# A change to a kernel

A Trainium2 kernel in Tile. Each change is traced through the code before it is run; then its result is given, and at the end why.

## The inputs

From the reference program:

~~~python
D_MODEL = 1024
BATCH = 1
SEQ = 512
DEPTH = 2
ATTN_WIDTH = D_MODEL // 2
HEAD_DIM = 64
N_ATTN_HEADS = ATTN_WIDTH // HEAD_DIM
CONV_WIDTH = D_MODEL - ATTN_WIDTH
CONV_K = 3
DILATED_BRANCHES = ((128, 1), (512, 4), (2048, 16))
BLOCK = 128
D_FF = 2816
N_SUB = 3
N_MOD = 3
IN_COLS = 3 * ATTN_WIDTH + 3 * CONV_WIDTH
EPS = 1e-6
NEG = -1e30
kernel_name = "hymba_dilated_attn_shortconv_macaron"
_drawn_inputs = setup_inputs
def setup_inputs(seed: int = 0) -> dict:
    key = jax.random.key(seed)
    ks = jax.random.split(key, 14)
    D = D_MODEL
    nrm = jax.random.normal
    return {
        "x": nrm(ks[0], (BATCH, SEQ, D), jnp.float32),
        "c": nrm(ks[1], (BATCH, D), jnp.float32),
        "w_ada": nrm(ks[2], (DEPTH, D, N_SUB * N_MOD * D), jnp.float32) * (0.5 * D ** -0.5),
        "b_ada": nrm(ks[3], (DEPTH, N_SUB * N_MOD * D), jnp.float32) * 0.02,
        "norm_g": 1.0 + 0.02 * nrm(ks[4], (DEPTH, N_SUB, D), jnp.float32),
        "w_in": nrm(ks[5], (DEPTH, D, IN_COLS), jnp.float32) * D ** -0.5,
        "q_norm_g": 1.0 + 0.02 * nrm(ks[6], (DEPTH, HEAD_DIM), jnp.float32),
        "k_norm_g": 1.0 + 0.02 * nrm(ks[7], (DEPTH, HEAD_DIM), jnp.float32),
        "conv_w": nrm(ks[8], (DEPTH, CONV_K, CONV_WIDTH), jnp.float32) * CONV_K ** -0.5,
        "conv_b": nrm(ks[9], (DEPTH, CONV_WIDTH), jnp.float32) * 0.02,
        "w_out": nrm(ks[10], (DEPTH, D, D), jnp.float32) * D ** -0.5,
        "ffn_w1": nrm(ks[11], (DEPTH, 2, D, 2 * D_FF), jnp.float32) * D ** -0.5,
        "ffn_w2": nrm(ks[12], (DEPTH, 2, D_FF, D), jnp.float32) * D_FF ** -0.5,
    }
def setup_inputs(seed=0):
    import zlib
    import numpy as np
    out = dict(_drawn_inputs(seed))
    spreads = {}
    factors = {'norm_g': 3.993, 'q_norm_g': 34.151, 'k_norm_g': 34.321, 'conv_b': 29.23}
    for name, (base, spread) in spreads.items():
        noise = np.random.default_rng([zlib.crc32(name.encode()), seed]).standard_normal(out[name].shape)
        drawn = base * np.exp(spread * noise) if base else spread * noise
        out[name] = __import__('jax').numpy.asarray(drawn.astype(out[name].dtype))
    for name, factor in factors.items():
        out[name] = (out[name] * factor).astype(out[name].dtype)
    return out
~~~

## The kernel

This version passes the check below.

~~~python
import math
from contextlib import ExitStack, nullcontext
import numpy as np
import concourse.bass as bass
import concourse.tile as tile
from concourse import mybir
from concourse._compat import with_exitstack
F32 = mybir.dt.float32
F32R = mybir.dt.float32r
BF16 = mybir.dt.bfloat16
I32 = mybir.dt.int32
AF = mybir.ActivationFunctionType
ALU = mybir.AluOpType
AX = mybir.AxisListType
D = 1024
S = 512
DEPTH = 2
KD = D // 128
HEADS = 8
HD = 64
DFF = 2816
NF = DFF // 128
EPS = 1e-6
NEG = -1e30
NP = NF // 2
PARTS = ((0, 4), (4, 4), (8, 3))
MIXER = (("heads", 0), ("heads", 1), ("conv", 0), ("heads", 2), ("heads", 3), ("conv", 1), ("conv", 2), ("conv", 3))
SUMMED = 1536
ROOTED = 2560
DRAINED = 3328
PACE = 768
LATER = 2048
EARLY = 128
AHEAD = 2
LOADED = 2
SUMS = 2
MOVING = {2: 0, 1: 1, 3: 2, 5: 3, 7: 4, 6: 5, 4: 6, 11: 1, 12: 0, 13: 1, 14: 0, 21: 6, 22: 2, 23: 6, 24: 2}
SPLIT = 3
HALVES = (slice(0, 256), slice(256, 512))
def _units(t):
    for l in range(DEPTH):
        for s in range(3):
            if s == 1:
                for kind, n in MIXER:
                    if kind == "heads":
                        for u in range(4):
                            yield ("qkv", l, n, u), t["w_qkv"][l, n, u], 768
                    else:
                        for c in (2, 1, 0):
                            yield ("gcu", l, n, c), t["w_gcu"][l, n, c], D
                for j in range(KD):
                    yield ("out", l, j), t["w_out"][l, j], D
                continue
            which = s // 2
            for group in _ffn_order():
                for u in group:
                    if u[0] == "part":
                        p = u[1]
                        for j in range(KD):
                            src = t["w2a"][l, which, p, j] if p < 2 else t["w2b"][l, which, j]
                            yield ("w2", l, which, p, j), src, 2 * PARTS[p][1] * 128
                    elif u[1] < 20:
                        yield ("w1", l, which, *u), t["w1"][l, which, u[0]], D
def _ffn_order():
    order = [[(0, 11), (0, 12)], [(0, 13), (0, 14)], [(0, 21), (0, 22)], [(0, 23), (0, 24)], [(1, 1), (1, 2)]]
    ends = [p0 + n - 1 for p0, n in PARTS]
    for n in range(1, NP - 2):
        order += [[(n, 5)], [(n, 6)]]
        if n - 1 in ends:
            order += [[("part", ends.index(n - 1))]]
        order += [[u] for u in ((n + 1, 1), (n, 7), (n + 1, 2), (n, 4), (n, 3))]
    n, m = NP - 2, NP - 1
    order += [[u] for u in ((n, 5), (n, 6), (m, 1), (n, 7), (m, 2), (m, 5), (m, 6), (n, 4), (m, 7), (n, 3), (m, 4),
                            (m, 3))]
    return order + [[("part", len(PARTS) - 1)]]
@with_exitstack
def trunk(ctx: ExitStack, tc: tile.TileContext, t: dict):
    nc = tc.nc
    PSUM = bass.MemoryType.PSUM
    base = ctx.enter_context(tc.tile_pool(name="base", bufs=1))
    wp = ctx.enter_context(tc.tile_pool(name="wp", bufs=1))
    tmp = ctx.enter_context(tc.tile_pool(name="tmp", bufs=1))
    psum = ctx.enter_context(tc.tile_pool(name="psum", bufs=1, space=PSUM))
    def acc_bank():
        return psum.tile([128, 512], F32, name="acc", tag="acc", bufs=6)
    def tp_bank(dt=F32):
        return psum.tile([128, 512], dt, name="tp", tag="tp", bufs=2)
    s_bank = acc_bank
    def half_kb(name):
        return tmp.tile([128, S], F32, name=name, tag="ev", bufs=8)
    def sums():
        return tmp.tile([128, S], F32, name="ssq", tag="ssq", bufs=1)
    cb = base.tile([128, D], F32, name="cb")
    x = [base.tile([128, S], F32, name=f"x{j}") for j in range(KD)]
    par = base.tile([128, t["par"].shape[1]], F32, name="par")
    b_ada = par[:, 0:144].rearrange("p (l s m j) -> p l s m j", l=DEPTH, s=3, m=3)
    norm_g = par[:, 144:192].rearrange("p (l s j) -> p l s j", l=DEPTH, s=3)
    conv_w = par[:, 192:216].rearrange("p (l j k) -> p l j k", l=DEPTH, j=4)
    conv_b = par[:, 216:224].rearrange("p (l j) -> p l j", l=DEPTH)
    ident = base.tile([128, 128], F32, name="ident")
    mask = base.tile([128, 512], F32, name="mask")
    identr = base.tile([128, 128], F32R, name="identr")
    ones = base.tile([128, 1], F32, name="ones")
    nc.vector.memset(ones, 1.0)
    row = base.tile([1, 128], F32, name="row")
    nc.vector.memset(row, 1.0)
    qkg = base.tile([128, DEPTH, 4, HD], F32, name="qkg")
    def late_constants():
        nc.sync.dma_start(mask, t["mask"])
        nc.sync.dma_start(qkg.rearrange("p l q h -> p (l q h)"), t["qkg"].to_broadcast([128, DEPTH * 4 * HD]))
        nc.vector.tensor_copy(identr, ident)
        for l in range(DEPTH):
            nc.vector.tensor_scalar(qkg[:, l, 0:2], qkg[:, l, 0:2], HD ** -0.5, None, op0=ALU.mult)
    def raw_tile():
        return wp.tile([128, 1024], F32, name="raw", tag="raw", bufs=5)
    def load(src, n=1024):
        raw = raw_tile()[:, :n]
        nc.sync.dma_start(raw, src)
        return raw
    def halves(key, raw, n=1024):
        pool, bufs = place.get(key, (wp, 4))
        hi = pool.tile([128, 1024], F32R, name="whi", tag="whi", bufs=bufs)[:, :n]
        lo = pool.tile([128, 1024], F32R, name="wlo", tag="wlo", bufs=bufs)[:, :n]
        nc.scalar.activation(hi, raw, AF.Copy)
        nc.vector.tensor_tensor(out=lo, in0=raw, in1=hi.bitcast(F32), op=ALU.subtract)
        return hi, lo
    order = list(_units(t))
    loaded, fetched = {}, []
    blocks = {}
    sum_pool = []
    def add_block(out, src):
        nc.gpsimd.dma_start(out, src, accum_op=ALU.add)
    def load_unit(key, src, n):
        if key[0] != "w1":
            return load(src, n)
        b11, b12, b21, b22 = (src[b] for b in range(4))
        pair, which = key[:4], key[4]
        if which > 10:
            return load(src[which - 11])
        b = blocks.setdefault(pair, {})
        if which == 1:
            b[11] = sum_pool[0].tile([128, 1024], F32, name="left", tag="left", bufs=3)
            nc.sync.dma_start(b[11], b11)
            return b[11]
        if which == 5:
            b["sum"] = sum_pool[0].tile([128, 1024], F32, name="sum", tag="sum", bufs=2)
            nc.sync.dma_start(b["sum"], b21)
            add_block(b["sum"], b22)
            return b["sum"]
        if which == 2:
            b[12] = load(b12)
            return b[12]
        return load(b22) if which == 4 else None
    def split_unit(key, raw, src, n):
        if key[0] != "w1" or key[4] > 10:
            return halves(key, raw, n)
        pair, which = key[:4], key[4]
        b = blocks[pair]
        if which == 6:
            raw = b.pop("sum")
        elif which == 7:
            raw = b.pop(11)
        elif which == 3:
            raw = blocks.pop(pair)[12]
        out = halves(key, raw)
        if which == 1:
            nc.scalar.activation(raw, raw, AF.Copy, scale=-1.0)
        elif which == 5:
            nc.vector.tensor_tensor(out=raw, in0=raw, in1=b[11], op=ALU.add)
            add_block(b[11], src[2])
        elif which == 6:
            nc.vector.tensor_tensor(out=b[12], in0=b[12], in1=raw, op=ALU.subtract)
        return out
    place = {}
    lead = [AHEAD, LOADED, SUMS]
    hold = [len(order)]
    def fetch(upto):
        for i in range(min(upto + lead[1] + lead[2], len(order))):
            key, src, n = order[i]
            if i not in loaded and (i < upto + lead[1] or key[0] == "w1" and key[4] == 5):
                loaded[i] = load_unit(key, src, n)
        for i in range(len(fetched), min(upto, hold[0])):
            key, src, n = order[i]
            fetched.append(split_unit(key, loaded[i], src, n))
            loaded[i] = None
    used = [0]
    def weights(*key):
        i = used[0]
        used[0] += 1
        assert order[i][0] == key, (order[i][0], key)
        fetch(i + 1 + lead[0])
        return fetched[i]
    steps = []
    def after(columns, step):
        steps.append([columns, step])
    def tick(columns):
        if steps:
            steps[0][0] -= columns
            while steps and steps[0][0] <= 0:
                over, step = steps.pop(0)
                step()
                if steps:
                    steps[0][0] += over
    def flush():
        while steps:
            steps.pop(0)[1]()
    def bulk(out, a, b, first, last):
        product(out, a, b, first, last)
        tick(out.shape[-1])
    def product(out, a, b, first, last):
        nc.tensor.matmul(out, a[0], b[0], start=first, stop=False)
        nc.tensor.matmul(out, a[0], b[1], start=False, stop=False)
        nc.tensor.matmul(out, a[1], b[0], start=False, stop=last)
    def shared_bulk(out, a, b, first):
        for i, (p, q) in enumerate(((a[0], b[0]), (a[0], b[1]), (a[1], b[0]))):
            nc.tensor.matmul(out, p, q, start=first and i == 0, stop=i == 2, skip_group_check=True)
        tick(out.shape[-1])
    mods = {}
    def mod_tile(l, s):
        raw = base.tile([128, 3, KD], F32, name=f"mod{l}{s}")
        fin = base.tile([128, 3, KD], F32, name=f"fin{l}{s}")
        mods[l, s] = raw, fin
        return raw, fin
    def ada_load(l, s, m, j):
        w = wp.tile([128, D], F32, name="ada", tag="ada", bufs=2)
        nc.sync.dma_start(w, t["w_ada"][l, (s * 3 + m) * KD + j])
        return w
    def ada_job(w, l, s, m, j):
        raw, _ = mods[l, s]
        nc.vector.scalar_tensor_tensor(w, w, 1.0, cb, op0=ALU.mult, op1=ALU.mult,
                                       accum_out=raw[:, m, j:j + 1])
    def ada_norm(l, s, j):
        raw, fin = mods[l, s]
        nc.vector.tensor_tensor(out=fin[:, 0:2, j], in0=raw[:, 0:2, j], in1=b_ada[:, l, s, 0:2, j], op=ALU.add)
        nc.vector.scalar_tensor_tensor(fin[:, 1, j], fin[:, 1, j], 1.0, norm_g[:, l, s, j],
                                       op0=ALU.add, op1=ALU.mult)
    def ada_gate(l, s):
        raw, fin = mods[l, s]
        nc.vector.tensor_tensor(out=fin[:, 2], in0=raw[:, 2], in1=b_ada[:, l, s, 2], op=ALU.add)
        if s != 1:
            nc.vector.tensor_scalar(fin[:, 2], fin[:, 2], 0.5, None, op0=ALU.mult)
    jobs = []
    ended = []
    ready = []
    def next_job(n=1):
        for _ in range(n):
            if jobs:
                fetch_job(2)
                f, args = jobs.pop(0)
                w = ready.pop(0)
                with tc.issue_after(ended[0].ins) if ended else nullcontext():
                    f(*w, *args)
    def fetch_job(n):
        for f, args in jobs[len(ready):n]:
            ready.append([ada_load(*args)] if f is ada_job else [])
    def later(l, s):
        def gate(l, s):
            for j in range(KD):
                jobs.append((ada_job, (l, s, 2, j)))
            jobs.append((ada_gate, (l, s)))
        def norm(l, s):
            mod_tile(l, s)
            for j in range(KD):
                for m in range(2):
                    jobs.append((ada_job, (l, s, m, j)))
            jobs.append((ada_norm, (l, s, slice(0, KD))))
        if s == 0:
            gate(l, 0 if l == 0 else 1)
            if l == 0:
                norm(l, 1)
                gate(l, 1)
            norm(l, 2)
            if l > 0:
                gate(l, 2)
        elif l + 1 < DEPTH:
            gate(l, 2)
            norm(l + 1, 0)
            gate(l + 1, 0)
            norm(l + 1, 1)
    def rsqrt(ss, n, inv):
        def small(dt=F32):
            return tmp.tile([128, 8], dt, name="sm", tag="sm", bufs=24)[:, :n]
        def product(p, q):
            o = small()
            nc.vector.tensor_tensor(out=o, in0=p, in1=q, op=ALU.mult)
            return o
        def line(p, k, c, dt=F32):
            o = small(dt)
            nc.vector.tensor_scalar(o, p, k, c, op0=ALU.mult, op1=ALU.add)
            return o
        def joined(p, c, q, op):
            o = small()
            nc.vector.scalar_tensor_tensor(o, p, c, q, op0=op, op1=ALU.mult)
            return o
        a = line(ss, inv, EPS)
        y = line(a.bitcast(I32), -0.5, float(0x5F1FFFF9), I32).bitcast(F32)
        k = 0.703952253
        y = joined(joined(product(y, y), -k, a, ALU.mult), k * 2.38924456, y, ALU.add)
        e = product(product(y, y), a)
        return joined(product(line(e, 0.375, -1.25), e), 1.875, y, ALU.add)
    def squares(acc, j, cols):
        if j == 0:
            nc.scalar.activation(acc[:, cols], x[j][:, cols], AF.Square)
            return
        sq = half_kb("sq")[:, :cols.stop - cols.start]
        nc.scalar.activation(sq, x[j][:, cols], AF.Square)
        nc.vector.tensor_tensor(out=acc[:, cols], in0=acc[:, cols], in1=sq, op=ALU.add)
    def inv_rms(acc, n):
        ss = tp_bank()
        for i in range(n):
            nc.tensor.matmul(ss[:, i:i + 1], acc[:, i * 128:(i + 1) * 128], ones, start=(i == 0), stop=(i == n - 1),
                             skip_group_check=True)
        return rsqrt(ss[:, 0:n], n, 1.0 / D)
    def spread(r, rb=None):
        n = r.shape[-1]
        rb = tp_bank() if rb is None else rb
        for i in range(n):
            nc.tensor.transpose(rb[:, i * 128:(i + 1) * 128], r[:, i:i + 1].to_broadcast([128, 128]), ident)
        return rb[:, :n * 128]
    def new_h():
        two = [base.tile([128, 14 * S], F32R, name="h", tag="h", bufs=2) for _ in range(2)]
        return [two[k // 2][:, k % 2 * 7 * S:(k % 2 + 1) * 7 * S] for k in range(KD // 2)] + two
    def plain(h):
        hh = [h[k // 2][:, k % 2 * 1024:k % 2 * 1024 + 512] for k in range(KD)]
        hl = [h[k // 2][:, k % 2 * 1024 + 512:k % 2 * 1024 + 1024] for k in range(KD)]
        return hh, hl
    def moving(h, k, which):
        o = MOVING[which] * 512
        return h[k][:, o:o + 256], h[k][:, o + 256:o + 512]
    def scaled(z, l, s, rb, cols, j):
        nc.vector.scalar_tensor_tensor(z, x[j][:, cols], mods[l, s][1][:, 1, j:j + 1], rb, op0=ALU.mult, op1=ALU.mult)
    def shifted(hi, lo, l, s, z, j):
        shift = mods[l, s][1][:, 0, j:j + 1]
        nc.scalar.activation(hi, z, AF.Identity, bias=shift)
        nc.vector.scalar_tensor_tensor(lo, z, shift, hi.bitcast(F32), op0=ALU.add, op1=ALU.subtract)
    def modulate(h, l, s, rb, cols, j):
        hh, hl = plain(h)
        z = half_kb("z")[:, :cols.stop - cols.start]
        scaled(z, l, s, rb, cols, j)
        shifted(hh[j][:, cols], hl[j][:, cols], l, s, z, j)
    class Blocks:
        def __init__(self, l, s, h, pool, first):
            self.l, self.s, self.h, self.pool = l, s, h, pool
            self.first = [v.rearrange("p (k i n) -> p k i n", k=2, i=2) for v in first]
            self.late = {}
            self.made = set()
        def shift(self, out, z, j):
            nc.scalar.activation(out, z, AF.Identity, bias=mods[self.l, self.s][1][:, 0, j:j + 1])
        def early(self, rb, k):
            z = half_kb("z").rearrange("p (i n) -> p i n", i=2)
            v = self.first[k // 2][:, k % 2]
            for i, j in enumerate((2 * k + 1, 2 * k)):
                scaled(z[:, i], self.l, self.s, rb, HALVES[0], j)
                self.shift(v[:, i], z[:, i], j)
            to = self.h[k][:, 0:1024].rearrange("p (c i n) -> p c i n", c=2, i=2)
            split(to[:, :, 0], to[:, :, 1], v)
        def put(self, two, which, v):
            o = MOVING[which] * 512
            to = self.h[KD // 2 + two].rearrange("p (k c) -> p k c", k=2)[:, :, o:o + 512]
            split(to[:, :, 0:256], to[:, :, 256:512], v)
        def combine(self, out, a, b):
            nc.vector.tensor_tensor(out=out, in0=a, in1=b, op=ALU.subtract)
        def second(self, rb, two):
            b12, b22 = [self.pool.tile([128, S], F32, name="tv", tag="tv", bufs=4)
                        .rearrange("p (k n) -> p k n", k=2) for _ in range(2)]
            for i, v in enumerate((b12, b22)):
                for k in range(2):
                    j = 4 * two + 2 * k + i
                    scaled(v[:, k], self.l, self.s, rb, HALVES[1], j)
                    self.shift(v[:, k], v[:, k], j)
                self.put(two, 21 + i, v)
            self.late[two] = b12, b22, half_kb("t").rearrange("p (k n) -> p k n", k=2)
            self.made.update((p, two) for p in (21, 22, 23, 24, 3))
        def t1(self, two):
            b12, b22, t = self.late[two]
            self.combine(t, b12, self.first[two][:, :, 1])
            self.put(two, 5, t)
            self.made.add((5, two))
        def t2(self, two):
            b12, b22, t = self.late[two]
            self.combine(t, b22, t)
            self.put(two, 6, t)
            self.made.add((6, two))
        def t3(self, two):
            b12, b22, t = self.late[two]
            self.combine(b12, b12, b22)
            self.put(two, 7, b12)
            self.made.add((7, two))
        def t4(self, two):
            b12, b22, t = self.late[two]
            self.combine(t, self.first[two][:, :, 0], t)
            self.put(two, 4, t)
            self.made.add((4, two))
    def split(hi, lo, v):
        nc.scalar.activation(hi, v, AF.Copy)
        return nc.vector.tensor_tensor(out=lo, in0=v, in1=hi.bitcast(F32), op=ALU.subtract)
    class Tail:
        blocks = []
        def __init__(self, l, s):
            self.l, self.s = l, s
            self.nl, self.ns = (l, s + 1) if s < 2 else (l + 1, 0)
            self.last = self.nl == DEPTH
            if not self.last:
                self.acc = sums()
        def add(self, j, ps, cols, done):
            gate = mods[self.l, self.s][1][:, 2, j:j + 1]
            nc.vector.scalar_tensor_tensor(x[j][:, cols], ps, gate, x[j][:, cols], op0=ALU.mult, op1=ALU.add)
            if done and self.last:
                nc.sync.dma_start(t["out"][j][:, cols], x[j][:, cols])
            elif done:
                squares(self.acc, j, cols)
        def run(self, ks, key, done, pool=None, side_by_side=0, late=None, then=None):
            ws = {}
            n = len(ks) + (late is not None)
            def products(ps, j, cols, which):
                for i in which:
                    a = [w[:, i * 128:(i + 1) * 128] for w in ws[j]]
                    bulk(ps, a, [v[:, cols] for v in ks[i]], i == 0, i == n - 1)
            def part(j, cols):
                ps = acc_bank()[:, :cols.stop - cols.start]
                products(ps, j, cols, range(n))
                self.add(j, ps, cols, done)
            full = KD - SPLIT if done else KD
            j0 = 0
            if side_by_side:
                banks = [acc_bank() for _ in range(2)]
                for j in range(2):
                    ws[j] = weights(*key, j)
                    products(banks[j], j, slice(0, S), range(n - side_by_side))
                if late:
                    ks.append(late())
                for j in range(2):
                    products(banks[j], j, slice(0, S), range(n - side_by_side, n))
                    self.add(j, banks[j], slice(0, S), done)
                if then:
                    then()
                j0 = 2
            for j in range(j0, full):
                if not done:
                    next_job()
                ws[j] = weights(*key, j)
                part(j, slice(0, S))
                if not done and j < KD - 1:
                    next_job()
            if full == KD:
                return None
            for j in range(full, KD):
                ws[j] = weights(*key, j)
            fetch(used[0] + (4 if key[0] == "out" else 4 - SPLIT))
            h = blocks = None
            if not self.last:
                h = new_h()
                blocks = Blocks(self.nl, self.ns, h, *pool()) if self.ns != 1 else None
            def norm(cols):
                r = []
                after(SUMMED, lambda: r.append(inv_rms(self.acc[:, cols], 2)))
                after(SUMMED if blocks and cols.start else ROOTED, lambda: r.append(spread(r[0])))
                return r
            def change(half, r):
                for j in range(KD):
                    after(EARLY, lambda j=j: modulate(h, self.nl, self.ns, r[1], HALVES[half], j))
            r = None
            for cols in HALVES:
                for j in range(full, KD):
                    part(j, cols)
                if self.last:
                    continue
                flush()
                r = norm(cols)
                if cols.start:
                    continue
                if blocks:
                    for k in range(KD // 2):
                        after(EARLY, lambda k=k, r=r: blocks.early(r[1], k))
                else:
                    change(0, r)
            if blocks:
                self.blocks[:] = [blocks]
                for two in range(2):
                    after(EARLY, lambda two=two: blocks.second(r[1], two))
                for step in (blocks.t1, blocks.t2, blocks.t3):
                    for two in range(2):
                        after(LATER, lambda step=step, two=two: step(two))
            elif not self.last:
                change(1, r)
            return h
    def evacuation(l, which, hid_pool):
        banks, sums_of = {}, {}
        hid = {}
        waiting = []
        def opened():
            while waiting:
                in_halves(*waiting.pop(0))
        def silu(v):
            nc.scalar.activation(v, v, AF.Silu)
        def added(n, i, bank):
            v = sums_of[n, i]
            nc.vector.tensor_tensor(out=v, in0=bank, in1=v, op=ALU.add)
            return v
        def copied(n, i):
            sums_of[n, i] = half_kb("ev")
            nc.scalar.activation(sums_of[n, i], banks[n, "a"], AF.Copy)
        def hidden(n, half, gate, up):
            v = half_kb("hid")
            nc.vector.tensor_tensor(out=v, in0=up, in1=gate, op=ALU.mult)
            if hid_pool:
                in_halves(n, half, v)
            else:
                waiting.append((n, half, v))
        def in_halves(n, half, v):
            if n not in hid:
                hp = hid_pool[0]
                hid[n] = [hp.tile([128, 2, S], F32R, name=m, tag=m, bufs=PARTS[0][1]) for m in ("hidh", "hidl")]
            a, b = [z[:, :, HALVES[half]] for z in hid[n]]
            ended[:] = [split(a, b, v.rearrange("p (f n) -> p f n", f=2))]
        def done(n, p):
            if p == 1:
                copied(n, 1)
            elif p == 2:
                silu(added(n, 1, banks.pop((n, "b"))))
            elif p == 6:
                copied(n, 2)
            elif p == 7:
                copied(n, 3)
                added(n, 3, banks[n, "c"])
            elif p == 4:
                hidden(n, 0, sums_of.pop((n, 1)), banks.pop((n, "a")))
            elif p == 3:
                gate = added(n, 2, banks.pop((n, "c")))
                silu(gate)
                hidden(n, 1, gate, sums_of.pop((n, 3)))
                sums_of.pop((n, 2))
            elif p in (12, 22):
                sums_of[n, p] = half_kb("ev")
                nc.scalar.activation(sums_of[n, p], banks.pop((n, BANKS[p])), AF.Silu)
            elif p in (14, 24):
                hidden(n, p // 20, sums_of.pop((n, p - 2)), banks.pop((n, BANKS[p])))
        return banks, done, hid, opened
    BANKS = {1: "a", 6: "a", 7: "a", 4: "a", 2: "b", 5: "c", 3: "c",
             11: 11, 12: 11, 13: 21, 14: 21, 21: 12, 22: 12, 23: 22, 24: 22}
    kept = {}
    class Feed:
        def __init__(self, l, which, h, group, banks):
            self.h, self.group, self.banks = h, group, banks
            self.opened = set()
            self.ws = []
            for n, p in group:
                if p == 11:
                    hold[0] = used[0] + 4
                self.ws.append(kept.pop(p) if p > 20 else weights("w1", l, which, n, p))
                if 10 < p < 20:
                    kept[p + 10] = self.ws[-1]
                if p in (1, 2, 5, 11, 13, 21, 23):
                    banks[n, BANKS[p]] = acc_bank()
                    self.opened.add((n, p))
        def step(self, k):
            for (n, p), w in zip(self.group, self.ws):
                while (2 < p < 10 or p > 20) and (p, k // 2) not in Tail.blocks[0].made:
                    steps.pop(0)[1]()
                for f in range(2):
                    o = (f * 4 + k) * 128
                    shared_bulk(self.banks[n, BANKS[p]][:, f * 256:f * 256 + 256], [v[:, o:o + 128] for v in w],
                                moving(self.h, k, p), (n, p) in self.opened and k == f == 0)
    def feed(l, which, h, group, banks, done):
        f = Feed(l, which, h, group, banks)
        for k in range(KD // 2):
            f.step(k)
        for n, p in group:
            done(n, p)
        if group[-1][1] > 20:
            release(group[-1][1] == 24)
    def release(last):
        if last:
            hold[0] = len(order)
            for two in range(2):
                after(LATER, lambda two=two: Tail.blocks[0].t4(two))
        else:
            hold[0] += 2
        fetch(used[0] + (AHEAD if last else 2))
    def ffn(l, s, h, carried, groups=()):
        which = s // 2
        tail = Tail(l, s)
        later(l, s)
        pool = []
        banks, done, hid, opened = evacuation(l, which, pool)
        todo = _ffn_order()
        if groups:
            todo = todo[groups[1]:]
            groups[0](banks, done)
        while todo[0][0] != (1, 4):
            feed(l, which, h, todo.pop(0), banks, done)
        flush()
        carried.close()
        stack = ExitStack()
        pool.append(stack.enter_context(tc.tile_pool(name="hid", bufs=1)))
        opened()
        for at, group in enumerate(todo):
            if group[0][0] != "part":
                feed(l, which, h, group, banks, done)
                if group[0][1] in (7, 3):
                    left = len(jobs) - (2 * KD - 1) * sum(g[0][0] == "part" and g[0][1] < len(PARTS) - 1 for g in todo[at:])
                    places = sum(g[0][1] in (7, 3) for g in todo[at:])
                    next_job(max(0, -(-left // places)))
                continue
            p = group[0][1]
            p0, np = PARTS[p]
            ks = [[z[:, f] for z in hid[n]] for n in range(p0, p0 + np) for f in range(2)]
            def room():
                hp = pool[0]
                return (stack.enter_context(tc.tile_pool(name="next", bufs=1)),
                        [hp.tile([128, D], F32, name="hva", tag=m, bufs=PARTS[0][1]) for m in ("hidh", "hidl")])
            out = tail.run(ks, ("w2", l, which, p), p == len(PARTS) - 1, room, 2 if p == len(PARTS) - 1 else 0)
        assert not jobs, len(jobs)
        return out, stack
    def mixer(l, s, h):
        hh, hl = plain(h)
        spare = [z[:, 4 * S:] for z in h[:KD // 2]]
        turns = {"v": 0, "abb": 0}
        def spare_part(name, n):
            i = turns[name]
            turns[name] = (i + 1) % (12 if name == "v" else 6)
            per = 3 * S // n
            return spare[i // per + (0 if name == "v" else 2)][:, i % per * n:i % per * n + n]
        tail = Tail(l, s)
        mix = ExitStack()
        mp = mix.enter_context(tc.tile_pool(name="mix", bufs=1))
        finished = set()
        y = {}
        def project(g):
            ws = [weights("qkv", l, g, u) for u in range(4)]
            qk, v = [], []
            for pair in ((0, 1), (2, 3)):
                if g == 0 and pair[0]:
                    flush()
                banks = [acc_bank()[:, :384] for _ in pair]
                for k in range(KD):
                    o = (k % 2) * 384
                    for b, ps in zip(pair, banks):
                        tb = slice(b * 128, (b + 1) * 128)
                        bulk(ps, (hh[k][:, tb], hl[k][:, tb]), [w[:, o:o + 384] for w in ws[k // 2]],
                             k == 0, k == KD - 1)
                ss = tmp.tile([128, 8], F32, name="sm", tag="sm", bufs=24)
                raw = []
                for i, ps in enumerate(banks):
                    sq = mp.tile([128, 256], F32, name="qq", tag="qq", bufs=2)
                    nc.scalar.activation(sq, ps[:, 0:256], AF.Square)
                    nc.vector.reduce_sum(ss[:, 4 * i:4 * i + 4], sq.rearrange("p (a h) -> p a h", h=HD), axis=AX.X)
                    vt = spare_part("v", 256).rearrange("p (i m h) -> p i m h", i=2, m=2)
                    split(vt[:, :, 0], vt[:, :, 1], ps[:, 256:384].rearrange("p (i h) -> p i h", h=HD))
                    v.append(vt)
                    qn = mp.tile([128, 256], F32, name="qn", tag="qn", bufs=3).rearrange("p (a h) -> p a h", h=HD)
                    nc.vector.tensor_tensor(out=qn, in0=ps[:, 0:256].rearrange("p (a h) -> p a h", h=HD),
                                            in1=qkg[:, l], op=ALU.mult)
                    raw.append(qn)
                r = rsqrt(ss, 8, 1.0 / HD)
                for i, qn in enumerate(raw):
                    nc.vector.tensor_tensor(out=qn, in0=qn, op=ALU.mult,
                                            in1=r[:, 4 * i:4 * i + 4, None].to_broadcast([128, 4, HD]))
                    qt = mp.tile([128, 6, 2, HD], F32R, name="qk", tag="qk", bufs=4)
                    split(qt[:, 0:2, 0], qt[:, 0:2, 1], qn[:, 0:2])
                    split(qt[:, 2:4], qt[:, 4:6], qn[:, 2:4, None, :].to_broadcast([128, 2, 2, HD]))
                    qk.append(qt)
            return qk, v
        def attend(g, qk, v):
            y[g] = mp.tile([128, S], F32, name="ya", tag="y", bufs=8)
            stacks = [[None] * 3 for _ in range(2)]
            probs, moved = {}, {}
            def lift(i, n):
                stacks[i][n] = stack(qk, i + 2 * n)
            def soften(b, i):
                probs[b, i] = softmax(b, stacks[i])
            def turn(b, i):
                half = b // 2
                if b % 2 == 0:
                    moved[half, i] = [mp.tile([128, 4, 256], F32R, name=n, tag=n, bufs=2) for n in ("ph", "pl")]
                    for z in moved[half, i]:
                        nc.gpsimd.memset(z[:, 2 * half + 1, 0:128].bitcast(F32), 0.0)
                p = probs.pop((b, i))
                pt = tp_bank()
                for c in range(b + 1):
                    nc.tensor.transpose(pt[:, c * 128:(c + 1) * 128], p[:, c * 128:(c + 1) * 128], ident)
                hi, lo = [z[:, 0:b + 1, (b % 2) * 128:(b % 2 + 1) * 128] for z in moved[half, i]]
                split(hi, lo, pt[:, :(b + 1) * 128].rearrange("p (c n) -> p c n", n=128))
            def weigh(half, i):
                ps = s_bank()[:, :256]
                n = 2 * half + 2
                for c in range(n):
                    for m, z in enumerate(moved[half, i]):
                        nc.tensor.matmul(ps, v[c][:, i], z[:, c], start=c == m == 0, stop=c == n - 1 and m == 1)
                rows, others = slice(64 * i, 64 * i + 64), slice(64 - 64 * i, 128 - 64 * i)
                out = y[g][rows, HALVES[half]]
                nc.scalar.activation(out, ps[others], AF.Copy)
                nc.vector.tensor_tensor(out=out, in0=ps[rows], in1=out, op=ALU.add)
            todo = [(lift, i, n) for n in range(3) for i in range(2)]
            todo += [(soften, b, i) for b in range(2) for i in range(2)]
            todo += [(turn, 0, 0), (turn, 0, 1), (soften, 2, 0), (turn, 1, 0), (soften, 2, 1), (turn, 1, 1),
                     (soften, 3, 0), (weigh, 0, 0), (soften, 3, 1), (weigh, 0, 1)]
            todo += [(turn, b, i) for b in (2, 3) for i in range(2)]
            todo += [(weigh, 1, i) for i in range(2)]
            for n, (f, *args) in enumerate(todo):
                after(PACE if n else DRAINED, lambda f=f, args=args: f(*args))
            after(0, lambda: finished.add(g))
        def stack(qk, c):
            ps = tp_bank(F32R)
            for b in range(4):
                nc.tensor.transpose(ps[:, b * 128:(b + 1) * 128], qk[b][:, c], identr)
            st = spare_part("abb", S)
            nc.scalar.activation(st, ps.bitcast(F32), AF.Copy)
            return st
        def softmax(b, stacks):
            a, b1, b2 = stacks
            w = (b + 1) * 128
            n = max(w, 256)
            ps = s_bank()
            nc.tensor.matmul(ps[:, :n], a[:, b * 128:w], b1[:, :n], start=True, stop=False)
            nc.tensor.matmul(ps[:, :n], a[:, b * 128:w], b2[:, :n], start=False, stop=True)
            p = half_kb("p")[:, :w]
            m = tmp.tile([128, 8], F32, name="sm", tag="sm", bufs=24)
            nc.vector.tensor_tensor_reduce(out=p, in0=ps[:, :w], in1=mask[:, 512 - w:], scale=-1.0,
                                           scalar=3.0e38, op0=ALU.add, op1=ALU.min, accum_out=m[:, 0:1])
            nc.scalar.activation(p, p, AF.Exp, bias=m[:, 0:1], scale=-1.0, accum_out=m[:, 1:2])
            nc.vector.reciprocal(m[:, 2:3], m[:, 1:2])
            nc.vector.tensor_scalar(p, p, m[:, 2:3], None, op0=ALU.mult)
            return p
        def conv(j):
            ps = [None] * 3
            for c in (2, 1, 0):
                w = weights("gcu", l, j, c)
                p = acc_bank()
                for k in range(KD):
                    bulk(p, [v[:, k * 128:(k + 1) * 128] for v in w], (hh[k], hl[k]), k == 0, k == KD - 1)
                ps[c] = p
            gb, gc, u = ps
            cu = mp.tile([128, S + 2], F32, name="cu", tag="cu", bufs=1)
            nc.gpsimd.memset(cu[:, 0:2], 0.0)
            nc.scalar.activation(cu[:, 2:], u, AF.Copy)
            nc.vector.tensor_tensor(out=cu[:, 2:], in0=gc, in1=cu[:, 2:], op=ALU.mult)
            yt = mp.tile([128, S], F32, name="yc", tag="y", bufs=8)
            cw = conv_w[:, l, j]
            nc.scalar.activation(yt, cu[:, 2:], AF.Identity, bias=conv_b[:, l, j:j + 1], scale=cw[:, 2:3])
            nc.vector.scalar_tensor_tensor(yt, cu[:, 1:S + 1], cw[:, 1:2], yt, op0=ALU.mult, op1=ALU.add)
            nc.vector.scalar_tensor_tensor(yt, cu[:, 0:S], cw[:, 0:1], yt, op0=ALU.mult, op1=ALU.add)
            nc.vector.tensor_tensor(out=yt, in0=gb, in1=yt, op=ALU.mult)
            y[4 + j] = yt
        for kind, n in MIXER:
            if kind == "heads":
                attend(n, *project(n))
            else:
                conv(n)
        while finished < {0, 1, 2}:
            steps.pop(0)[1]()
        ks = []
        yh, yl = hh, hl
        yh[0], yl[0] = [tmp.tile([128, S], F32R, name="y0", tag="ev", bufs=8) for _ in range(2)]
        def halved(i, k):
            split(yh[i], yl[i], y[k])
            return yh[i], yl[i]
        for i, k in enumerate((4, 5, 6, 7, 0, 1, 2)):
            ks.append(halved(i, k))
        stack = ExitStack()
        op = []
        def last_heads():
            flush()
            return halved(KD - 1, 3)
        def room():
            mix.close()
            open_sums()
            op.append(stack.enter_context(tc.tile_pool(name="out", bufs=1)))
            for j in range(KD - SPLIT, KD):
                place["out", l, j] = op[0], SPLIT
        return tail.run(ks, ("out", l), True, lambda: (op[0], first_tiles(op[0])), 1, last_heads, room), stack
    def first_tiles(pool):
        return [pool.tile([128, D], F32, name="hva", tag="hva", bufs=2) for _ in range(2)]
    def open_sums():
        sum_stack.append(ExitStack())
        sum_pool[:] = [sum_stack[0].enter_context(tc.tile_pool(name="sum", bufs=1))]
    sum_stack = []
    mod_tile(0, 0)
    open_sums()
    stack = ExitStack()
    sp = stack.enter_context(tc.tile_pool(name="start", bufs=1))
    ada = []
    def load_ada():
        ada.append(sp.tile([128, 2, D], F32, name="ada", tag="ada", bufs=3))
        nc.sync.dma_start(ada[-1], t["w_ada"][0, 0:2 * KD].rearrange("(m j) p n -> j p m n", m=2)[len(ada) - 1])
    c = [half_kb("c")[0:1] for _ in range(2)]
    for half in range(2):
        nc.sync.dma_start(c[half], t["c"][:, half * 512:half * 512 + 512])
    load_ada()
    for j in range(KD):
        nc.sync.dma_start(x[j], t["xT"][j])
        if j == 3:
            nc.sync.dma_start(ident, t["ident"])
            nc.sync.dma_start(par, t["par"])
    load_ada()
    lead[:] = 0, 0, 0
    fetch(4)
    for half in range(2):
        ps = acc_bank()
        cols = slice(half * 512, half * 512 + 512)
        nc.tensor.matmul(ps, row, c[half], start=True, stop=True)
        nc.scalar.activation(cb[:, cols], ps, AF.Silu)
    for m in range(2):
        ada_job(ada[0][:, m], 0, 0, m, 0)
    acc = sums()
    for j in range(KD):
        squares(acc, j, slice(0, S))
    load_ada()
    load_ada()
    rb = spread(inv_rms(acc, 4), acc_bank())
    h = new_h()
    first = Blocks(0, 0, h, sp, first_tiles(sp))
    Tail.blocks[:] = [first]
    def side_by_side(banks, done):
        plain_groups = _ffn_order()[:4]
        feeds = [Feed(0, 0, h, sum(plain_groups[i:i + 2], []), banks) for i in (0, 2)]
        for k in range(KD // 2):
            for j in (2 * k, 2 * k + 1):
                for m in range(2) if j else ():
                    ada_job(ada[j][:, m], 0, 0, m, j)
                if j and len(ada) < KD:
                    load_ada()
            ada_norm(0, 0, slice(2 * k, 2 * k + 2))
            first.early(rb[:, 0:256], k)
            feeds[0].step(k)
            if k % 2:
                first.second(rb[:, 256:512], k // 2)
                feeds[1].step(k - 1)
                feeds[1].step(k)
        lead[:] = AHEAD, LOADED, SUMS
        for step in (first.t1, first.t2, first.t3):
            for two in range(2):
                after(LATER, lambda step=step, two=two: step(two))
        for group in plain_groups:
            for n, p in group:
                done(n, p)
        release(True)
        late_constants()
    groups = (side_by_side, 4)
    for l in range(DEPTH):
        for s in range(3):
            if s == 1:
                stack.close()
                sum_stack.pop().close()
                h, stack = mixer(l, s, h)
            else:
                h, stack = ffn(l, s, h, stack, groups)
                groups = ()
    stack.close()
    sum_stack.pop().close()
def _mask():
    p = np.arange(128)[:, None]
    s = np.arange(512)[None, :]
    dist = 384 + p - s
    n = np.zeros((128, 512), np.int64)
    for window, dilation in ((128, 1), (512, 4), (2048, 16)):
        n += (dist >= 0) & (dist <= window) & (dist % dilation == 0)
    return np.where(n > 0, np.log(np.maximum(n, 1)), NEG).astype(np.float32)
def _laid_out(inp):
    c = np.ascontiguousarray
    a = {k: np.asarray(v) for k, v in inp.items()}
    out = {}
    out["c"] = c(a["c"].reshape(1, D))
    out["xT"] = c(a["x"][0].T.reshape(KD, 128, S))
    out["w_ada"] = c(a["w_ada"].transpose(0, 2, 1).reshape(DEPTH, 72, 128, D))
    out["par"] = c(np.concatenate([
        a["b_ada"].reshape(DEPTH * 72, 128).T,
        a["norm_g"].reshape(DEPTH * 3 * KD, 128).T,
        a["conv_w"].reshape(DEPTH, 3, 4, 128).transpose(3, 0, 2, 1).reshape(128, 24),
        a["conv_b"].reshape(DEPTH * 4, 128).T], axis=1))
    out["ident"] = np.eye(128, dtype=np.float32)
    out["mask"] = _mask()
    q, k = a["q_norm_g"], a["k_norm_g"]
    out["qkg"] = c(np.stack([q, q, k, k], axis=1).reshape(1, DEPTH * 4 * HD))
    w = a["w_in"]
    qkv = w[:, :, :1536].reshape(DEPTH, 4, 2, 128, 3, 4, 128)
    out["w_qkv"] = c(qkv.transpose(0, 5, 1, 3, 2, 4, 6).reshape(DEPTH, 4, 4, 128, 768))
    gcu = w[:, :, 1536:].reshape(DEPTH, KD, 128, 3, 4, 128)
    out["w_gcu"] = c(gcu.transpose(0, 4, 3, 2, 1, 5).reshape(DEPTH, 4, 3, 128, D))
    wo = a["w_out"].reshape(DEPTH, KD, 128, KD, 128)
    wo = np.concatenate([wo[:, 4:], wo[:, :4]], axis=1)
    out["w_out"] = c(wo.transpose(0, 3, 2, 1, 4).reshape(DEPTH, KD, 128, D))
    w1 = a["ffn_w1"].reshape(DEPTH, 2, KD // 2, 2, 128, 2, NP, 2, 128)
    out["w1"] = c(w1.transpose(0, 1, 6, 5, 3, 4, 7, 2, 8).reshape(DEPTH, 2, NP, 4, 128, D))
    w2 = a["ffn_w2"].reshape(DEPTH, 2, NF, 128, KD, 128)
    wa = w2[:, :, :16].reshape(DEPTH, 2, 2, 8, 128, KD, 128)
    out["w2a"] = c(wa.transpose(0, 1, 2, 5, 4, 3, 6).reshape(DEPTH, 2, 2, KD, 128, D))
    out["w2b"] = c(w2[:, :, 16:].transpose(0, 1, 4, 3, 2, 5).reshape(DEPTH, 2, KD, 128, 768))
    return out
def kernel(**inputs):
    import concourse.bacc as bacc
    from concourse.bass_utils import run_bass_kernel_spmd as run
    nc = bacc.Bacc("TRN2", target_bir_lowering=False, num_devices=1, dynamic_dma_scratch_size=1024)
    arrays, aps = {}, {}
    for name, a in _laid_out(inputs).items():
        arrays[f"in_{name}"] = a
        aps[name] = nc.dram_tensor(f"in_{name}", a.shape, F32, kind="ExternalInput").ap()
    aps["out"] = nc.dram_tensor("out_0", (KD, 128, S), F32, kind="ExternalOutput").ap()
    with tile.TileContext(nc) as tc:
        trunk(tc, aps)
    r = run(nc, [arrays], core_ids=[0])
    out = r.results[0]["out_0"]
    return np.ascontiguousarray(out.reshape(D, S).T)[None]
~~~

## The check

Each version is built for the chip and then run in the instruction-level simulator with its race detector on. The run must end, and the outputs must be finite and agree with the reference within bounds. A version can fail by a data race, a semaphore race, a deadlock, NaN or inf, wrong values, a read of memory that it has not written, or a refusal by the build. The simulator fills memory that was never written with NaN and refuses most reads of bytes that still belong to an earlier tile. Tile gives a tile its slot at its first write; tiles of one tag take their slots in the order in which the code first writes them, while other ready work may be reordered; a deadlock over slots is found when the kernel is built. The race detector takes semaphore waits and drains, with what follows from them, as order. Queue order serves between TensorE's matmuls and transposes, except in the row-tile case below; on another engine it does not order a compute instruction's write after an earlier compute instruction's read, whatever the distance. It also counts as data races, when nothing orders them, two engines on one PSUM bank and 32-partition quadrant, reads included; two matmuls from different row tiles of one tiling mode into one bank and quadrant; and two Pool instructions in which different Q7 cores both read or both write the same 16 partitions, the cores being counted from each operand's start partition. A wait on an engine's compute instruction covers its earlier compute instructions. Most reads of SBUF or PSUM bytes last written under another tensor's name are refused, padding included.

## Change 1, to the kernel above

~~~diff
--- before.py
+++ after.py
@@ -594,13 +594,19 @@
         stack = ExitStack()
         pool.append(stack.enter_context(tc.tile_pool(name="hid", bufs=1)))
         opened()
+        share = 0
+        jobs_after_gate = len(jobs) - KD - 1
         for at, group in enumerate(todo):
             if group[0][0] != "part":
                 feed(l, which, h, group, banks, done)
-                if group[0][1] in (7, 3):
-                    left = len(jobs) - (2 * KD - 1) * sum(g[0][0] == "part" and g[0][1] < len(PARTS) - 1 for g in todo[at:])
-                    places = sum(g[0][1] in (7, 3) for g in todo[at:])
-                    next_job(max(0, -(-left // places)))
+                left = len(jobs) - (2 * KD - 1) * sum(g[0][0] == "part" and g[0][1] < len(PARTS) - 1 for g in todo[at:])
+                places = sum(g[0][0] != "part" for g in todo[at:])
+                share += max(0, left) / places
+                if (l, s) == (0, 0) and len(jobs) > jobs_after_gate:
+                    share = 1
+                if share >= 1 or places == 1:
+                    next_job(round(share))
+                    share = 0
                 continue
             p = group[0][1]
             p0, np = PARTS[p]
~~~

### Trace

1. The diff has one hunk, in `ffn`. It adds `share` and `jobs_after_gate = len(jobs) - KD - 1`. It calls `next_job` after any non-part group instead of only after groups 7 and 3, counts `places` over all non-part groups, and forces `share = 1` in the first FFN until nine jobs have run. Touched: the order of `ada_job`, `ada_gate` and `ada_norm`; tag "ada" in `wp` (bufs=2); the `mod` and `fin` tiles. No new tile, bank, shape or operand.

2. Job counts from `later`. `gate` gives 8 + 1 = 9 jobs, `norm` gives 16 + 1 = 17.
(0,0): gate(0,0), norm(0,1), gate(0,1), norm(0,2) = 52.
(0,2): gate(0,2), norm(1,0), gate(1,0), norm(1,1) = 52.
(1,0): gate(1,1), norm(1,2), gate(1,2) = 35.
(1,2): none, since `l + 1 < DEPTH` fails.

3. Jobs used by a part that is not done. `full = KD`, and `side_by_side` is 0. Each j calls `next_job()` before `part`, and again after it for `j < KD - 1`: 8 + 7 = 15, which agrees with `2 * KD - 1`. The last part has `done` true and runs none. Two such parts take up to 30.

4. The list `todo` after the `while` loop, with NP = 11 and `ends` = [3, 7, 10]. It begins at (1,4), (1,3): 2 groups. n = 2 and n = 3 give 7 each. For n = 4, (4,5) and (4,6) come first, and `n - 1` = 3 puts part 0 next. Before part 0: 2 + 14 + 2 = 18 groups. Between the parts: 5 + 21 (n = 5 to 7) + 2 = 28 groups. After part 1: 5 + 12 = 17 groups. Total 63 non-part groups, then part 2. `places` counts the current group, so it runs from 63 down to 1 and never divides by zero.

5. Which reads depend on the job order? `Tail.add` reads `gate = mods[self.l, self.s][1][:, 2, j:j + 1]`, for every part, done or not. `fin[:, 2]` is written only by `ada_gate`, the ninth job of its `gate` list. In part 0 the first `add` comes after one more `next_job()`. So at least 8 jobs must have run before part 0 wherever the list opens with the FFN's own gate: (0,0) and (0,2). For (1,0) the gate was made in (0,2). For (1,2) it was made in (1,0).

6. FFN (0,0). `jobs_after_gate` = 52 − 9 = 43. Trips 1 to 9 see `len(jobs)` = 52 down to 44, all above 43, so `share = 1` and one job runs each trip. The ninth is `ada_gate(0, 0)`, at trip 9 of 18. The forced branch closes this case well before part 0.

7. FFN (0,2). The forced branch is guarded by `(l, s) == (0, 0)`, so only the running share applies. `left` = jobs − 30 = 22 at the start.
Trips 1 to 3: 22/63 + 22/62 + 22/61 = 0.349 + 0.355 + 0.361 = 1.065. `round` gives 1; one job runs and `share = 0` drops the 0.065.
Trips 4 to 6: 21/60 + 21/59 + 21/58 = 1.068, job 2.
Trips 7 to 9: 20/57 + 20/56 + 20/55 = 1.072, job 3.
Trips 10 to 12: 19/54 + 19/53 + 19/52 = 1.076, job 4.
Trips 13 to 15: 18/51 + 18/50 + 18/49 = 1.080, job 5.
Trips 16 to 18: 17/48 + 17/47 + 17/46 = 1.085, job 6.
Two terms never reach 1 (about 0.72), so six jobs have run when part 0 starts: `ada_job(0, 2, 2, j)` for j = 0 to 5.

8. Comparison with the old rule for (0,2). Places were groups 7 and 3: (1,3), two each for n = 2 to 8, and four at the end, 19 in all. Before part 0 there were five: ceil(22/19) = 2, ceil(20/18) = 2, ceil(18/17) = 2, ceil(16/16) = 1, ceil(15/15) = 1. That is 8 jobs, and the `next_job()` at j = 0 ran `ada_gate` just ahead of the first `add`. The old code met the bound of step 5 exactly. The new count is two short.

9. Part 0 of (0,2) in the new order.
j = 0, before `part`: job 7, `ada_job(0, 2, 2, 6)`.
`part(0, ...)`: `self.add` issues `scalar_tensor_tensor(x[0], ps, gate, x[0], ...)` with `gate` = `fin02[:, 2, 0:1]`.
j = 0, after `part`: job 8, `ada_job(0, 2, 2, 7)`.
j = 1, before `part`: job 9, `ada_gate(0, 2)`, the first write of `fin02[:, 2]`.
So the add for j = 0 reads column (2, 0) before its writer in program order. The adds for j = 1 to 7 come after it.

10. Did anything write those bytes earlier? `fin02` was made by `mod_tile(0, 2)` in `norm(0, 2)` during (0,0). `ada_norm` writes `fin[:, 0:2, j]` and `fin[:, 1, j]`, elements 0 to 15 of each row; element 16 is not among them. No memset covers `fin`. The tile already holds its slot from that first write, so nothing delays the read, and the later `ada_gate` is traced as a write after this read, both on VectorE. The read is ordered and meets 4 bytes per partition that the kernel never wrote under this name. If they went through as NaN fill, `x[0]` would be NaN from that add onward.

11. Is there an earlier stop, at `assert not jobs`? After part 1, `left` equals `len(jobs)`. The ratio in (0,2) stays near 0.36: after part 0, 31 jobs remain, `left` = 16 over 45 places. About 9 jobs run in 28 trips, leaving about 7 for 17 places after part 1. On the last trip `places == 1` and `share` ≥ `left`, so `round(share)` ≥ `left`; `next_job` tests `if jobs`, so an excess is harmless. The list empties in every FFN, and with no jobs in (1,2) `next_job(0)` does nothing. The assert holds.

12. Other consumers. `norm` results for the next sublayer are read in part 2, after the last non-part group has drained the list, so they are written in time. In (1,0), `left` = 5 at the start; gate(1,1) is read in the mixer, after the drain.

13. Slots of "ada". `fetch_job(2)` keeps at most two loads ahead, and each `ada_job` frees its tile needing only `cb` and its DMA. `issue_after(ended[0].ins)` points at an instruction traced earlier. Before the first `in_halves`, `opened()` has already filled `ended`. No cycle arises from the new call sites.

14. Weighing. The build should succeed (steps 11 and 13), and (0,0) is closed by the forced branch. The fault in steps 7 to 10 depends only on trace-time arithmetic and so is certain on every schedule: the first add of part 0 in FFN (0,2) reads `fin02[:, 2, 0:1]` before `ada_gate` writes it. The unwritten read is met first; NaN in `x[0]` would only follow from it. The version is expected to fail at that read.

Verdict before the run: it reads memory that it has not written, or goes out of bounds (chance of passing: 3 in 100).

### Result

The version read memory that it had not written, or went out of bounds.

~~~text
RuntimeError: Attempt to read data for sbuf tensor fin02_208 (id: 68) accessed memory that's uninitialized
~~~

## Trying a fix

Steps 7 to 10 found this fault: `fin02_208` is the tile `fin02`, whose column `[:, 2, 0:1]` is read by the first add of part 0 before `ada_gate(0, 2)`. The guard `(l, s) == (0, 0)` must also admit (0, 2), where the gate list comes first too.

~~~diff
--- before.py
+++ after.py
@@ -603,5 +603,5 @@
                 places = sum(g[0][0] != "part" for g in todo[at:])
                 share += max(0, left) / places
-                if (l, s) == (0, 0) and len(jobs) > jobs_after_gate:
+                if l == 0 and len(jobs) > jobs_after_gate:
                     share = 1
                 if share >= 1 or places == 1:
~~~

In (0, 2) `jobs_after_gate` is 43, so trips 1 to 9 run one job each and `ada_gate(0, 2)` comes at trip 9 of 18, before part 0. Then 43 jobs leave 13 beyond the 30 of the parts, over 54 places, and the last trip drains the rest. (1, 0) keeps its order. No tile is added; the remaining risk is a slot or ordering fault behind the first, which looks small. Chance of passing: 92 in 100.

The patched version passed the check.

The pass confirms that one job per group through trip 9 puts `ada_gate(0, 2)` ahead of part 0, and that no second fault lay behind the first; the patched version was not run on a chip. The patch cures the order itself. It gives up the even pacing of the first nine jobs in FFN (0,2). Eight jobs before part 0 would do, so a slower forcing spread over its 18 groups would serve too.

## Why change 1 failed

The rule comes from the code: `Tail.add` reads the gate column of `fin` in every part, and only `ada_gate`, the ninth job of a `gate` list, writes it. A list that opens with the FFN's own gate therefore owes eight jobs before part 0. The original kernel ran 2+2+2+1+1 = 8 jobs first, and the `next_job()` at j = 0 then put `ada_gate` just ahead of the first add.

On a chip (not run) the add would scale the first partial sum for `x[0]` by stale SBUF bytes instead of the gate, since the write follows the read in the code.

The trace in hindsight. Step 7 decided it: six jobs before part 0 of FFN (0,2), against the eight that step 5 required; steps 9 and 10 carried that to the read. One sentence of step 13 is false as written: only `in_halves` fills `ended`, and `opened()` fills it by making the first `in_halves` calls, so it is filled before the first `next_job`, not before the first `in_halves`. The step's conclusion stands. The message settles that the build and `assert not jobs` went through (steps 11 and 13), and that the unwritten read stops the run before any NaN. Step 11's counts of 9 and 7 jobs were estimates; a recount gives the same. Its ratio does not stay near 0.36, though: it is 7/17, about 0.41, after part 1, and rises further; the drain on the last trip does not depend on it. The pass of the patched version bears out step 6's pattern for (0,2) as well.

To carry over. When a change re-paces a queue of deferred jobs, count for every call of the loop how many jobs have been issued before the first read of each job's output. A special case guarded for one sublayer must be tested against every sublayer whose queue opens with its own gate.
